# A change to a kernel

A Trainium2 kernel in Tile. Each change is traced through the code before it is run; then its result is given, and at the end why.

## The inputs

From the reference program:

~~~python
D_MODEL = 1024
BATCH = 1
SEQ = 512
DEPTH = 4
CHUNK = 64
QBLOCK = 128
ROPE_THETA = 10000.0
EPS = 1e-6
N_MIXERS = 3
N_A = (DEPTH + 2) // 3
N_B = (DEPTH + 1) // 3
N_C = DEPTH // 3
A_WIDTH = D_MODEL
CONV_WIDTH = 3
B_HEADS = 16
B_HEAD_DIM = 64
B_WIDTH = B_HEADS * B_HEAD_DIM
IDX_HEADS = 8
IDX_DIM = 64
IDX_ROPE_DIM = 32
TOPK_MAX = 256
B_IN_COLS = 4 * B_WIDTH + IDX_HEADS * IDX_DIM + IDX_DIM + IDX_HEADS
C_HEADS = 16
C_Q_LORA = 384
C_KV_LORA = 256
C_NOPE = 64
C_ROPE = 32
C_V = 64
C_QK = C_NOPE + C_ROPE
C_WIDTH = C_HEADS * C_V
C_IN_COLS = C_Q_LORA + C_KV_LORA + C_ROPE + C_WIDTH
DEPTH_2 = 1
CTX_LEN = 256
GRID_W = 64
NA_HEADS = 8
HEAD_DIM = 64
NA_WIDTH = NA_HEADS * HEAD_DIM
NA_WIN_ROWS = 8
NA_WIN_COLS = 16
GM_GROUPS = 8
GM_CHUNK = 128
GM_WIDTH = D_MODEL // 2
GM_GROUP_DIM = GM_WIDTH // GM_GROUPS
PEER_HEADS = 8
PEER_N_KEYS = 128
PEER_EXPERTS = PEER_N_KEYS * PEER_N_KEYS
PEER_TOPK = 16
PEER_QDIM = 256
PEER_HALF = PEER_QDIM // 2
PEER_BLOCK = 128
def setup_inputs(seed=0):
    out = dict(first_inputs(seed))
    for name, value in second_inputs(seed + 1).items():
        if name != "x":
            out[name + "_2"] = value
    return out
def setup_inputs(seed=0):
    import zlib
    import numpy as np
    out = dict(_drawn_inputs(seed))
    spreads = {}
    factors = {'a_conv_b': 2.838,
     'b_norm': 4.298,
     'b_q_norm': 8.0,
     'b_k_norm': 8.0,
     'c_norm': 8.0,
     'c_q_lat_norm': 8.0,
     'c_kv_lat_norm': 8.0,
     'c_q_norm': 8.0,
     'c_k_norm': 8.0,
     'ctx_2': 8.0,
     'c_ctx_2': 5.755,
     'ada_b_2': 4.896,
     'norm1_g_2': 28.963,
     'norm2_g_2': 200.0,
     'na_rpb_2': 200.0,
     'gm_ln_g_2': 200.0,
     'gm_bs_2': 64.0,
     'w_proj_a_2': 3.868,
     'final_g_2': 180.287,
     'peer_u_2': 2.773}
    for name, (base, spread) in spreads.items():
        noise = np.random.default_rng([zlib.crc32(name.encode()), seed]).standard_normal(out[name].shape)
        drawn = base * np.exp(spread * noise) if base else spread * noise
        out[name] = __import__('jax').numpy.asarray(drawn.astype(out[name].dtype))
    for name, factor in factors.items():
        out[name] = (out[name] * factor).astype(out[name].dtype)
    return out
~~~

## The kernel

This version passes the check below. Parts that the changes do not touch are left out, as marked.

~~~python
import itertools
import numpy as np
from contextlib import ExitStack, contextmanager
import concourse.bacc as bacc
import concourse.bass as bass
import concourse.tile as tile
from concourse import bass_utils, mybir
from concourse._compat import with_exitstack
F32 = mybir.dt.float32
F32R = mybir.dt.float32r
I32 = mybir.dt.int32
U32 = mybir.dt.uint32
AF = mybir.ActivationFunctionType
OP = mybir.AluOpType
# ... lines 15 to 17 left out
KD = 8
S = 512
NT = 4
# ... lines 21 to 29 left out
TD = 3
ND = 320
HALF = 64
# ... lines 33 to 35 left out
class Stream:
# ... lines 37 to 40 left out
        self.units, self.pos, self.loaded, self.split = units, 0, 0, 0
        self.al, self.asp = ahead_load, ahead_split
        self.r, self.hl = {}, {}
# ... lines 44 to 48 left out
            t = pool.tile([128, ap.shape[1]], F32, name="wraw")
# ... lines 50 to 54 left out
    def _split(self, upto):
        nc = self.nc
        while self.split < min(self.loaded, upto):
# ... lines 58 to 60 left out
            h = self.hi.tile([128, n], F32R, name="whi")
# ... lines 62 to 65 left out
            else:
                nc.vector.tensor_tensor(l, t, h.bitcast(F32), OP.subtract)
            self.hl[self.split] = (h, l)
            self.split += 1
    def next(self, key):
        assert self.units[self.pos][0] == key, (self.units[self.pos][0], key)
        self.pos += 1
        self.pump()
        return self.hl.pop(self.pos - 1)
@with_exitstack
def program(ctx, tc, A, out, upto=99, dbg=None):
    nc = tc.nc
    V, SC, G, PE = nc.vector, nc.scalar, nc.gpsimd, nc.tensor
    dbg = dbg or {}
    const = ctx.enter_context(tc.tile_pool(name="const", bufs=1))
    bigp = ctx.enter_context(tc.tile_pool(name="big", bufs=5))
    wraw = ctx.enter_context(tc.tile_pool(name="wraw", bufs=2))
    whi = ctx.enter_context(tc.tile_pool(name="whi", bufs=4))
    wlo = ctx.enter_context(tc.tile_pool(name="wlo", bufs=4))
    sm = ctx.enter_context(tc.tile_pool(name="sm", bufs=2))
    w2 = ctx.enter_context(tc.tile_pool(name="w2", bufs=8))
    psp = {}
    @contextmanager
    def layer_pools(l):
        g = 2 if l in (1, 2) else 3
        with tc.tile_pool(name=f"g{l}", bufs=g, space=PSUM) as psp["g"], tc.tile_pool(name=f"a{l}", bufs=8 - g, space=PSUM) as psp["a"]:
            with tc.tile_pool(name=f"layer{l}", bufs=1) as lp:
                yield lp
    dram = ctx.enter_context(tc.tile_pool(name="dram", bufs=1, space=bass.MemoryType.DRAM))
    def big(shape, dt, name):
        return bigp.tile(shape, dt, name=name, tag="big")
    def bank(shape=(128, S), pool="a"):
        return psp[pool].tile(list(shape), F32, name="bank" + pool, tag="bank" + pool)
    def gbank():
        return bank(pool="g")
    def tmp(shape, dt=F32, name="w2"):
        return w2.tile(shape, dt, name=name, tag="w2")
    ldp = ctx.enter_context(tc.tile_pool(name="ld", bufs=2))
    def loaded(src, shape=(128, S), pool=None):
        t = pool.tile(list(shape), F32, name="z") if pool else ldp.tile(list(shape), F32, name="ld", tag="ld")
        nc.sync.dma_start(t, src)
        return t
    units = []
    def plan(name, order=None):
        a = A[name]
        n = a.shape[0]
        for i in (order if order is not None else range(n)):
            units.append(((name, i), a[i]))
    plan("a_in0")
# ... lines 115 to 132 stand in the diff
    for m in range(NT):
        plan("w_k", [m])
        plan("w_v", [m])
    plan("w_g")
    for m in range(NT):
        for name in ("w_k", "w_v", "w_q"):
            plan(name, [m])
        plan("w_gates", [m - 1] if m else [])
    plan("w_gates", list(range(3, 16)))
    plan("w_p")
    plan("w_out")
    for m in range(0, 16, 2):
        plan("p_wq", [m, m + 1])
        if m >= 16 - 2 * EARLY:
            plan("p_u", [m // 2 - 8 + EARLY])
    plan("p_u", list(range(EARLY, AHEAD + MORE)))
    for i in range(128):
        plan("p_v", [i])
        if MORE <= i < 128 - AHEAD:
            plan("p_u", [i + AHEAD])
    W = Stream(nc, (wraw, whi, wlo), units, 4, 2)
    gains = const.tile([128, 53], F32, name="gains")
    nc.sync.dma_start(gains, A["gains"])
    x0 = big([128, KD, S], F32, "X")
    for n in range(4):
        nc.sync.dma_start(x0[:, 2 * n:2 * n + 2], A["xT"][:, 2 * n:2 * n + 2])
        if n < 2:
            W.al = n + 1
            W.pump()
    ident = const.tile([128, 128], F32, name="ident")
    nc.sync.dma_start(ident, A["ident"])
# ... lines 164 to 167 left out
    W.al = 4
    accp = ctx.enter_context(tc.tile_pool(name="acc", bufs=1))
    def rsqrt(v, n, name):
        y = sm.tile([128, n], F32, name="rs_y" + name)
        t = sm.tile([128, n], F32, name="rs_t" + name)
        V.tensor_scalar(y.bitcast(I32), v.bitcast(I32), -0.5, 1597463007.0, OP.mult, OP.add)
        for _ in range(3):
# ... lines 175 to 178 left out
    class Normed:
# ... lines 180 to 200 left out
        def form(self, k, ts=slice(None)):
# ... lines 202 to 207 left out
        def finish(self, row=True):
            nt = self.n // 128
            ps = bank()
            for t in range(nt):
                PE.matmul(ps[:, t:t + 1], self.acc[:, t * 128:(t + 1) * 128], ones, start=True, stop=True)
            v = sm.tile([128, nt], F32, name="nv")
            V.tensor_scalar(v, ps[:, :nt], 1.0 / D, EPS, OP.mult, OP.add)
            self.r = rsqrt(v, nt, "n")
            if row:
                pr = bank()
                for t in range(nt):
                    PE.transpose(pr[:, t * 128:(t + 1) * 128], self.r[:, t:t + 1].to_broadcast([128, 128]), ident)
                self.row = self.sums[1] if self.sums else accp.tile([128, self.n], F32, name="row", tag="acc")
                SC.activation(self.row, pr[:, :self.n], AF.Copy)
    def gemm_t(ps, w, xh, xl, kk, o=0, ks=None):
        h, l = w
        for k in ks or range(kk):
            a, b = (x[:, o + k * 128:o + (k + 1) * 128] for x in (h, l))
            PE.matmul(ps, a, xh[:, k, :], start=k == 0, stop=False)
            PE.matmul(ps, a, xl[:, k, :], start=False, stop=False)
            PE.matmul(ps, b, xh[:, k, :], start=False, stop=k == kk - 1)
    def gemm_pair(keys, nrm, mix):
        ws, ps = [W.next(k) for k in keys], [gbank() for _ in keys]
# ... lines 231 to 234 left out
    def split(src, h, l, scale=None):
        SC.activation(h, src, AF.Copy)
        V.tensor_tensor(l, src, h.bitcast(F32), OP.subtract)
    def short_conv(j, nrm, after, lp, src, dst, side):
# ... lines 239 to 241 left out
        OH = big([128, KD, S], F32R, "OH")
        OL = big([128, KD, S], F32R, "OL")
        nrm.finish(row=True)
# ... lines 245 to 278 left out
    def out_proj(name, oh, ol, after, src, dst, gate=None):
        for m in range(KD):
            w = W.next((name, m))
            xo = loaded(src[:, m, :])
            ps = gbank()
            gemm_t(ps, w, oh, ol, KD)
            x = xo if dst[1] else dst[0][:, m, :]
            if gate is None:
                V.tensor_tensor(x, ps, xo, OP.add)
            else:
                V.scalar_tensor_tensor(x, ps, gate[:, m:m + 1], xo, OP.mult, OP.add)
            if after is not None:
                after.add(m, x)
            if dst[1]:
                nc.sync.dma_start(dst[0][:, m, :], x)
# ... lines 294 to 296 left out
    def row(name):
# ... lines 298 to 323 left out
    def rope_tables(lp, half, lo, g=None, scale=1.0, name="", tiles=None):
        c, s = tiles or (lp.tile([128, NT, 2 * half], F32, name=name + x) for x in "cs")
        for a in range(2):
            d, o = slice(a * half, (a + 1) * half), slice((1 - a) * half, (2 - a) * half)
            sg = -1.0 if a == 0 else 1.0
            if g is None:
                V.tensor_scalar(c[:, :, d], trig[:, 0, :, lo:lo + half], scale, None, OP.mult)
                V.tensor_scalar(s[:, :, d], trig[:, 1, :, lo:lo + half], sg * scale, None, OP.mult)
            else:
                V.scalar_tensor_tensor(c[:, :, d], trig[:, 0, :, lo:lo + half], scale,
                                       g[:, None, d].to_broadcast([128, NT, half]), OP.mult, OP.mult)
                V.scalar_tensor_tensor(s[:, :, d], trig[:, 1, :, lo:lo + half], sg * scale,
# ... lines 336 to 355 left out
    def gemm_n(keys, c, kqs, xh, xl, evac, nt=NT):
        us = [W.next(k) for k in keys]
        blocks = [(h[:, q * c:(q + 1) * c], l[:, q * c:(q + 1) * c]) for (h, l), n in zip(us, kqs) for q in range(n)]
        for t in range(nt):
            ps = gbank()[:, :c]
            for k, (wh, wl) in enumerate(blocks):
# ... lines 362 to 364 left out
                PE.matmul(ps, b, wh, start=False, stop=k == len(blocks) - 1)
            evac(t, ps)
    def gemm_m(key, n, xh, xl, scale, out):
        h, l = W.next(key)
        ps = gbank()
        for k in range(KD):
            a, b = (x[:, k * n:(k + 1) * n] for x in (h, l))
            PE.matmul(ps[:n], a, xh[:, k, :], start=k == 0, stop=False)
            PE.matmul(ps[:n], a, xl[:, k, :], start=False, stop=False)
            PE.matmul(ps[:n], b, xh[:, k, :], start=False, stop=k == KD - 1)
        x = tmp([128, S])
        SC.activation(x[:n], ps[:n], AF.Copy)
        p = bank()
        for t in range(NT):
# ... lines 379 to 389 stand in the diff
        PE.matmul(o, q[0][qs], k[0][ks], start=True, stop=False)
        PE.matmul(o, q[0][qs], k[1][ks], start=False, stop=False)
        PE.matmul(o, q[1][qs], k[0][ks], start=False, stop=True)
    def dots_pair(os, q, k, qs, ks):
        for i, (x, y) in enumerate(((0, 0), (0, 1), (1, 0))):
            for a, o in enumerate(os):
                p = slice(64 * a, 64 * a + 64)
                PE.matmul(o, q[x][p, qs], k[y][p, ks], start=i == 0, stop=i == 2)
    class Fixed:
        def __init__(self, pool, **tiles):
            self.pool, self.tiles = pool, {n: itertools.cycle(t) for n, t in tiles.items()}
        def tile(self, shape, dt, name, bufs):
            if name not in self.tiles:
                return self.pool.tile(shape, dt, name=name, bufs=bufs)
            return next(self.tiles[name])
    chunk_mask = const.tile([128, S], F32, name="chunk_mask")
    V.memset(chunk_mask, 0.0)
    V.memset(chunk_mask[0:64, S - 64:], BIG)
    def softmax(lg, mask, p, rs):
        mn = sm.tile([128, 1], F32, name="mn", bufs=8)
# ... lines 410 to 483 stand in the diff
        V.tensor_copy(w, rs.rearrange("p a t -> p t a")[:, :, :, None].to_broadcast([128, NT, 2, 64]))
        p = bank()
# ... lines 486 to 502 stand in the diff
        QS = big([128, 4096], F32, "QS")
        QI = QS[:, :2048].rearrange("p (t d) -> p t d", t=NT)
        ci, si = rope_tables(lp, 16, 32, tiles=[QS[:, o:o + 128].rearrange("p (t d) -> p t d", t=NT) for o in (3744, 3872)])
        KI = QS[:, 2048:2048 + 544].rearrange("p (t d) -> p t d", t=NT)
        nrm.finish()
        def ev_qi(c):
            def evac(t, ps):
                x = QI[:, t, c * 256:(c + 1) * 256]
                SC.activation(x, ps, AF.Copy, scale=nrm.r[:, t:t + 1])
# ... lines 512 to 514 left out
        def ev_ki(t, ps):
            SC.activation(KI[:, t, 64:], ps, AF.Copy, scale=nrm.r[:, t:t + 1])
# ... lines 517 to 523 left out
        ki = pair_t(lambda t: KI[:, t, :128])
        masks = {0: chunk_mask[:, S - 128:]}
        score = {1: QS[:, 2592:2848], 2: QS[:, 2848:3232], 3: QS[:, 3232:3744]}
        for m in range(4):
            qi = pair_t(lambda t: QI[:, t, m * 128:(m + 1) * 128])
            for t in range(1, NT):
                n = 128 * (t + 1)
                for a in range(2):
                    h, pp = 2 * m + a, slice(64 * a, 64 * a + 64)
                    ps = bank()
                    dots(ps[:, :n], qi, ki, (pp, slice(t * 128, t * 128 + 128)), (pp, slice(0, n)))
                    rl = tmp([128, n])
                    SC.activation(rl, ps[:, :n], AF.Relu)
                    if h == 0:
                        V.tensor_scalar(score[t], rl, wi[:, t, h:h + 1], None, OP.mult)
                    else:
                        V.scalar_tensor_tensor(score[t], rl, wi[:, t, h:h + 1], score[t], OP.mult, OP.add)
        def topk(t):
            n = 128 * (t + 1)
            x = score[t]
            V.memset(x[0:64, n - 64:n], -3.0e38)
            for _ in range(16):
                m8 = sm.tile([128, 8], F32, name="m8")
# ... lines 547 to 549 left out
            masks[t] = x
        def project(s_):
            qk = []
            for j, (name, c, s) in enumerate((("q2", cq, sq_), ("k2", ck, sk))):
                ss = sm.tile([128, NT, 4], F32, name=f"ss{j}")
                x4 = lp.tile([128, NT, 256], F32, name=name, bufs=2)
                def evac(t, ps):
                    q2 = tmp([128, 4, 64])
                    SC.activation(x4[:, t], ps, AF.Copy, scale=nrm.r[:, t:t + 1])
                    SC.activation(q2.rearrange("p h d -> p (h d)"), ps, AF.Square, scale=nrm.r[:, t:t + 1])
                    V.tensor_reduce(ss[:, t], q2, AX.X, OP.add)
# ... lines 561 to 570 stand in the diff
            for i in range(2):
                for j, (x4, ss, c, s) in enumerate(qk):
                    h2 = slice(2 * i, 2 * i + 2)
                    x = x4.rearrange("p t (h d) -> p t h d", d=64)[:, :, h2]
                    rms = sm.tile([128, NT, 2], F32, name="rms")
                    V.tensor_scalar(rms, ss[:, :, h2], 1.0 / 64, EPS, OP.mult, OP.add)
                    r = rsqrt(rms.rearrange("p t h -> p (t h)"), 8, "h").rearrange("p (t h) -> p t h", h=2)
                    if j == 0:
                        f = r.rearrange("p t h -> p h t")
                        V.tensor_copy(rq[:, 0, h2], f)
                        V.tensor_scalar(rq[:, 1, h2], f, -1.0, None, OP.mult)
                    else:
                        V.tensor_tensor(x, x, r[:, :, :, None].to_broadcast([128, NT, 2, 64]), OP.mult)
# ... lines 584 to 608 stand in the diff
        topk(2)
# ... lines 610 to 616 stand in the diff
        CH, CL = C1[:, :5], C2[:, :5]
        cq, sq_ = rope_tables(lp, 16, 32, row("c_q")[:, 64:], -float(np.float32(96 ** -0.5)), "mq")
        ck, sk = rope_tables(lp, 16, 32, row("c_k")[:, 64:], 1.0, "mk")
        qg, gg = (lp.tile([96, 1], F32, name=n) for n in ("qg", "gg"))
        V.memset(gg, 1.0)
        for t, n in ((qg, "c_q"), (gg, "c_k")):
            nc.sync.dma_start(t[:64], A["rows"][0, ROWS[n][0]:ROWS[n][0] + 64, None])
        V.scalar_tensor_tensor(gg[:64], qg[:64], -float(np.float32(96 ** -0.5)), gg[:64], OP.mult, OP.mult)
        fac = lp.tile([128, 2, NT], F32, name="fac")
        nrm.finish()
        lat_ps = bank()
        for i, (m0, m1) in enumerate(((0, 3), (3, 5))):
            acc = tmp([128, S])
            for m in range(m0, m1):
                w = W.next(("c_lat", m))
                ps = gbank()
                gemm_t(ps, w, nrm.h, nrm.l, KD)
                g = gains[:, 32 + m:33 + m]
                SC.activation(CH[:, m], ps, AF.Copy, scale=g)
                V.scalar_tensor_tensor(CL[:, m], ps, g, CH[:, m].bitcast(F32), OP.mult, OP.subtract)
# ... lines 637 to 644 left out
        v8 = sm.tile([128, 2, NT], F32, name="v8")
        r2 = sm.tile([128, NT], F32, name="r2x")
        V.tensor_tensor(r2, nrm.r, nrm.r, OP.mult)
        for i, n in enumerate((384, 256)):
# ... lines 649 to 652 left out
        KR = lp.tile([128, NT, 32], F32, name="KR")
        kr2 = lp.tile([128, NT], F32, name="kr2")
        def ev_kr(t, ps):
            SC.activation(KR[:, t], ps, AF.Copy, scale=nrm.r[:, t:t + 1])
            q2 = sm.tile([128, 32], F32, name="krq")
            SC.activation(q2, KR[:, t], AF.Square, accum_out=kr2[:, t:t + 1])
            rope(KR[:, t, None, :], ck[:, t], sk[:, t], 16, 1)
        gemm_m(("c_kr", 0), 32, nrm.h, nrm.l, nrm.r, ev_kr)
        def project(g):
# ... lines 662 to 668 stand in the diff
                SC.activation(Q[:, t].rearrange("p h d -> p (h d)"), ps, AF.Copy, scale=fac[:, 0, t:t + 1])
                SC.activation(q2.rearrange("p h d -> p (h d)"), ps, AF.Square, scale=fac[:, 0, t:t + 1])
                V.tensor_reduce(ss[:, 0, t], q2, AX.X, OP.add)
            gemm_n([("c_uqa", g), ("c_uqb", g)], 384, (2, 1), CH[:, 0:3], CL[:, 0:3], ev_q)
            yield
            def ev_kv(t, ps):
                f = fac[:, 1, t:t + 1]
                ps = ps.rearrange("p (h d) -> p h d", d=128)
                q2 = tmp([128, 4, 64])
                SC.activation(q2, ps[:, :, :64], AF.Square, scale=f)
# ... lines 679 to 687 stand in the diff
            yield
            s_ = ss.rearrange("p a t h -> p (a t h)")
            V.tensor_scalar(s_, s_, 1.0 / 96, EPS, OP.mult, OP.add)
            r = rsqrt(s_, 32, "h").rearrange("p (a t h) -> p a t h", a=2, t=NT)
            V.tensor_copy(rq[:, 0], r[:, 0].rearrange("p t h -> p h t"))
            V.tensor_scalar(rq[:, 1], rq[:, 0], -1.0, None, OP.mult)
            for i in range(2):
                h2 = slice(2 * i, 2 * i + 2)
                def rb(a, n):
                    return r[:, a, :, h2, None].to_broadcast([128, NT, 2, n])
                rope4(Q[:, :, h2, 64:], cq, sq_, 16, 2)
                kn = K[:, :, h2, :64]
# ... lines 700 to 737 stand in the diff
    def conditions(n):
        cbs = big([128, 2, D], F32, "cbs")
        for i, c in enumerate(("c", "c_ctx")[:n]):
            nc.sync.dma_start(cbs[:, i], A[c].to_broadcast([128, D]))
            SC.activation(cbs[:, i], cbs[:, i], AF.Silu)
        return cbs
    def ada_part(lp, n):
        w = lp.tile([128, D], F32, name="adaw", bufs=2)
        nc.sync.dma_start(w, A["ada_w"][n])
        c, k = divmod(n, KD)
        if c < 2:
            half = sm.tile([128, 2], F32, name="half")
# ... lines 750 to 766 left out
    def ctx_norm():
        raw = big([128, KD + 2, 256], F32, "ctx")
        nc.sync.dma_start(raw[:, :KD], A["ctxT"])
        HC = big([128, 2, KD, 256], F32R, "HC")
# ... lines 771 to 774 left out
        n.finish()
# ... lines 776 to 778 left out
    def second(nrm, after, lp, src, dst):
        def ctx_keys(w):
            pc = gbank()
            gemm_t(pc[:, :256], w, hc[0].h, hc[0].l, KD)
            CK = lp.tile([128, 2, 256], F32R, name="nck", bufs=NT)
            split(pc[:, :256], CK[:, 0], CK[:, 1])
            return CK
        def ctx_values(w):
# ... lines 787 to 793 left out
            CV = lp.tile([128, 256], F32, name="ncv", bufs=NT)
# ... lines 795 to 854 left out
        def project(m):
            KK, QQ = (lp.tile([128, 2, S], F32R, name=n, bufs=2) for n in ("kk", "qq"))
            VV = lp.tile([128, S], F32, name="vv", bufs=2)
            CK, CV = ctx[m]
            done[m] = [*((x[:, 0], x[:, 1]) for x in (QQ, KK)), VV, (CK[:, 0], CK[:, 1]), CV]
            w = W.next(("w_k", m))
            ps = gbank()
            gemm_t(ps, w, nrm.h, nrm.l, KD)
            x = cols_first(ps)
            for lo, n, to in ((56, 8, 0), (0, 56, 64)):
                h, l = (KK[:, i, to:to + 8 * n].rearrange("p (c r) -> p c r", r=8) for i in range(2))
                split(x[:, lo:lo + n], h, l)
            yield
            w = W.next(("w_v", m))
            ps = gbank()
            gemm_t(ps, w, nrm.h, nrm.l, KD)
            x = cols_first(ps)
            vt = tmp([128, S])
            for lo, n, to in ((56, 8, 0), (0, 56, 64)):
                SC.activation(vt[:, to:to + 8 * n].rearrange("p (c r) -> p c r", r=8), x[:, lo:lo + n], AF.Copy)
            p = bank()
            for b in range(NT):
                PE.transpose(p[:, b * 128:(b + 1) * 128], vt[:, b * 128:(b + 1) * 128], ident)
            SC.activation(VV, p, AF.Copy)
            yield
            w = W.next(("w_q", m))
            ps = gbank()
            gemm_t(ps, w, nrm.h, nrm.l, KD)
            x = cols_first(ps)
            h, l = (QQ[:, i].rearrange("p (c r) -> p c r", r=8) for i in range(2))
            SC.activation(h, x, AF.Copy, scale=0.125)
            V.scalar_tensor_tensor(l, x, 0.125, h.bitcast(F32), OP.mult, OP.subtract)
            yield
        bias = [lp.tile([128, S], F32, name=f"bias{i}") for i in range(2)]
# ... lines 889 to 891 left out
        done, P, rs, y = {}, {}, {}, {}
        def first(m, cb):
            QQ, KK, _, CK, _ = done[m]
            if cb == 0:
                rs[m] = sm.tile([128, 2, NT], F32, name="rs")
                P[m] = []
            lgs, qs = [bank(), bank()], slice(cb * 128, cb * 128 + 128)
            dots_pair([x[:, :256] for x in lgs], QQ, CK, qs, slice(0, 256))
            if cb < 3:
                dots_pair([x[:, 256:] for x in lgs], QQ, KK, qs, slice(cb * 128, cb * 128 + 256))
            else:
                dots_pair([x[:, 256:384] for x in lgs], QQ, KK, qs, slice(384, 512))
                dots_pair([x[:, 384:] for x in lgs], QQ, KK, qs, slice(0, 128))
            ps = [lp.tile([128, S], F32, name="np", bufs=4), tmp([128, S])]
            for a in range(2):
                bt = bias[count[0] % 2]
                count[0] += 1
                nc.sync.dma_start(bt[:, 256:], A["na_bias"][(2 * m + a) * 4 + cb])
                softmax(lgs[a], bt, ps[a], rs[m][:, a, cb:cb + 1])
            P[m].append(ps)
        def turned(m, j):
            _, _, VV, _, CV = done[m]
            if j < 2:
                cols = [(cb, j * 128) for cb in range(NT)]
                use = [(CV, j, (0, 512), (0, 512))]
            elif j == 2:
                cols = [(0, 256), (3, 384), (1, 384), (2, 256)]
                use = [(VV, 0, (0, 128), (0, 128)), (VV, 0, (384, 512), (128, 256)), (VV, 2, (128, 384), (256, 512))]
            else:
                cols = [(0, 384), (1, 256), (2, 384), (3, 256)]
                use = [(VV, 1, (0, 256), (0, 256)), (VV, 3, (256, 512), (256, 512))]
            turn = []
            for a in range(2):
                pt = bank()
                for i, (cb, c) in enumerate(cols):
                    PE.transpose(pt[:, i * 128:(i + 1) * 128], P[m][cb][a][:, c:c + 128], ident)
                turn.append(next(pts))
                if a:
                    V.tensor_copy(turn[a], pt)
                else:
                    SC.activation(turn[a], pt, AF.Copy)
            return use, turn
        def weighed(po, j, use, turn):
            for n, (v, b, o, c) in enumerate(use):
                for a in range(2):
                    d = b * 128 + 64 * a
                    PE.matmul(po[64 * a:64 * a + 64, slice(*o)], v[:, d:d + 64], turn[a][:, slice(*c)], start=j == 0,
                              stop=j == 3 and n == len(use) - 1)
        def second_(m):
            po, todo = gbank(), []
# ... lines 942 to 948 left out
            def finish():
                V.tensor_tensor(y_, y_, sums_inverse(rs.pop(m)), OP.mult)
                split(y_.rearrange("p (c r) -> p c r", r=8), cols_first(YS[0][:, 0, m]), cols_first(YS[0][:, 1, m]))
            return finish
        for _ in project(0):
# ... lines 954 to 959 left out
        def branch_gates(n):
# ... lines 961 to 963 left out
            s_ = tmp([128, S])
            SC.activation(s_, ps, AF.Sigmoid)
            nc.sync.dma_start(sg[n // 8, n % 8], s_)
        finish = None
        for m in range(NT):
            others = project(m + 1) if m + 1 < NT else iter(())
# ... lines 970 to 975 left out
            finish = second_(m)
# ... lines 977 to 982 left out
        for m in range(KD):
            w = W.next(("w_p", m))
            t_ = []
            for i in range(2):
                s_ = loaded(sg[i, m])
# ... lines 988 to 994 left out
    def peer(nrm, lp):
        W.more = lp
# ... lines 997 to 1001 left out
        NG = ND // 32
# ... lines 1003 to 1015 left out
        def s_part():
# ... lines 1017 to 1021 left out
            sg[i] = ldp.tile([128, ND], F32, name="park", tag="ld") if wait else sg_tile(i)
# ... lines 1023 to 1028 left out
        gate = lp.tile([128, 128], F32, name="gate")
# ... lines 1030 to 1034 left out
        bs, be = (lp.tile([128, 8, 16], F32, name=f"best{i}") for i in range(2))
        def choose(t, part=8):
            g = gate if t >= TD else lp.tile([128, 128], F32, name="g", tag="g")
            def candidates(h0):
# ... lines 1039 to 1042 left out
                for src, o in ((val[:, t, hs], cs[:, hs]), (ixf, ce[:, hs])):
                    at = 0
# ... lines 1045 to 1077 left out
        for m in range(16):
# ... lines 1079 to 1081 left out
            qs, keys = tmp([128, S]), loaded(A["p_keys"][m], (128, 128))
# ... lines 1083 to 1145 left out
        def gates():
            ready, steps = [], []
            for n in range(ND // 4):
                t, r = n // 32, n % 8
                if n % 32 == 0:
                    steps = []
                    if t < TD - 1:
                        g, steps = choose(t + 1)
                        steps.append(lambda g=g: columns(g))
                        if t == TD - 2:
                            steps.append(lambda g=g: halves(g))
                if r == 0:
                    st = big([128, 128, 32], F32, "stage")
                while len(ready) + n < min(n + 1 + LOOK, ND // 4):
                    ready.append(marks(len(ready) + n))
                oj, oi = ready.pop(0)
                ps = bank([128, 4, 128])
                for a in range(4):
                    PE.matmul(ps[:, a], oj[:, a], oi[:, a], start=True, stop=True)
                SC.activation(st[:, :, r * 4:r * 4 + 4], ps.rearrange("p t i -> p i t"), AF.Copy)
                if steps and r:
                    steps.pop(0)()
                if len(sg) < AHEAD + MORE - 6 and r in S_AT:
                    s_part()
                if r == 7:
                    to = gsp[:, :, n // 8] if n // 8 < NG - 1 else gsl
                    SC.dma_start(to.rearrange("c p x -> p c x"), st.rearrange("p (c i) t -> p c (i t)", i=4))
            assert not steps
            return st
# ... lines 1175 to 1189 left out
        _, steps = choose(TD)
        def hidden(two):
            for a in range(2):
                p = bank([128, 512])
                xs = [x[:, 4 * a:4 * a + 4, ND:ND + HALF] if two else x[:, 4 * a:4 * a + 4, ND + HALF:] for x in (nrm.h, nrm.l)]
                if two:
# ... lines 1196 to 1198 left out
                    xs = [y.rearrange("p k a t -> p k (a t)") for y in twice]
# ... lines 1200 to 1225 left out
        po = [[gbank() if b + 2 * a < 3 else bank() for b in range(2)] for a in range(TD)]
        def value_part(a, i, wx, w):
            ts = slice(a * 128, a * 128 + 128)
            parts = [x[:, ts] for x in wx[:2]] if a < TD - 1 else wx[2:]
            for b in range(2):
                ds = slice(b * 512, b * 512 + 512)
# ... lines 1232 to 1247 left out
        def final(t):
            y = big([128, 2, D], F32, "y")
            nc.sync.dma_start(y[:, 0], x4[t])
            for b in range(2):
                ds = slice(b * 512, b * 512 + 512)
                src = po[t][b] if t < TD else ysum[:, ds]
                if t == TD - 1:
                    SC.activation(y[:, 1, ds], src, AF.Copy)
                    src = bank()
# ... lines 1257 to 1269 left out
        step, used, held, fetched = 0, 0, [], []
# ... lines 1271 to 1350 left out
    nrm = Normed(gain(0))
# ... lines 1352 to 1355 left out
    for l in range(min(upto, 5)):
        after = Normed(gain(l + 1)) if l < 3 else None
        if l == 3:
            after = Normed(modg[:, 0], ada[:, 0])
        if l == 4:
            after = Normed(modg[:, 2], ada[:, 3])
        if l + 1 == upto and dbg:
            dst = (list(dbg.values())[0], True)
        elif l < 3:
            dst = (xd[l + 1], True)
        else:
            dst = (big([128, KD, S], F32, "X"), False)
        with layer_pools(l) as lp:
            layers[l](nrm, after, lp, xd[l], dst)
        nrm = after
# ... lines 1371 to 1475 left out
~~~

## The check

Each version is built for the chip and then run in the instruction-level simulator with its race detector on. The run must end, and the outputs must be finite and agree with the reference within bounds. A version can fail by a data race, a semaphore race, a deadlock, NaN or inf, wrong values, a read of memory that it has not written, or a refusal by the build. The simulator fills memory that was never written with NaN and refuses most reads of bytes that still belong to an earlier tile. Tile gives a tile its slot at its first write; tiles of one tag take their slots in the order in which the code first writes them, while other ready work may be reordered; a deadlock over slots is found when the kernel is built. The race detector takes semaphore waits and drains, with what follows from them, as order. Queue order serves between TensorE's matmuls and transposes, except in the row-tile case below; on another engine it does not order a compute instruction's write after an earlier compute instruction's read, whatever the distance. It also counts as data races, when nothing orders them, two engines on one PSUM bank and 32-partition quadrant, reads included; two matmuls from different row tiles of one tiling mode into one bank and quadrant; and two Pool instructions in which different Q7 cores both read or both write the same 16 partitions, the cores being counted from each operand's start partition. A wait on an engine's compute instruction covers its earlier compute instructions. Most reads of SBUF or PSUM bytes last written under another tensor's name are refused, padding included.

## Change 1, to the kernel above

~~~diff
--- before.py
+++ after.py
@@ -115,18 +115,19 @@
     plan("a_out0")
     plan("b_qi")
     plan("b_ki")
-    plan("b_z")
+    plan("b_z", list(range(4)))
     for s_ in range(4):
         for c in range(3):
             plan("b_in", [(4 * c + s_) * 2 + u for u in range(2)])
+    plan("b_z", list(range(4, 8)))
     plan("b_out")
     plan("c_lat")
     plan("c_kr")
-    plan("c_z")
-    for s_ in range(4):
-        plan("c_uqa", [s_])
-        plan("c_uqb", [s_])
-        plan("c_ukv", [s_])
+    for m in range(-1, KD):
+        if m < 6 and m % 2 == 0 or m < 0:
+            for name in ("c_uqa", "c_uqb", "c_ukv"):
+                plan(name, [m // 2 + 1])
+        plan("c_z", [m] if m >= 0 else [])
     plan("c_out")
     plan("a_in1")
     plan("a_out1")
@@ -379,11 +380,11 @@
             PE.transpose(p[:, t * n:(t + 1) * n], x[:n, t * 128:(t + 1) * 128], ident[:n, :n])
         for t in range(NT):
             out(t, p[:, t * n:(t + 1) * n])
-    def pair_t(src):
+    def pair_t(src, to=None):
         p = bank()
         for t in range(NT):
             PE.transpose(p[:, t * 128:(t + 1) * 128], src(t), ident)
-        h, l = tmp([128, S], F32R), tmp([128, S], F32R)
+        h, l = to or (tmp([128, S], F32R), tmp([128, S], F32R))
         split(p, h, l)
         return h, l
     def dots(o, q, k, qs, ks):
@@ -410,74 +411,79 @@
         V.tensor_tensor_reduce(p, lg, mask, 1.0, 0.0, OP.add, OP.max, mn)
         V.tensor_scalar(mn, mn, -1.0, None, OP.mult)
         SC.activation(p, p, AF.Exp, bias=mn, accum_out=rs)
-    def scores(at, q, k, qs, f, masks, rs):
-        banks = [bank() for _ in range(3)]
-        lg = {3: banks[0], 2: banks[1][:, :384], 0: banks[1][:, 384:], 1: banks[2][:, :256]}
-        P = {}
-        mn = sm.tile([128, NT], F32, name="mn4")
-        for t in lg:
-            dots(lg[t], q, k, (qs, slice(t * 128, t * 128 + 128)), (qs, slice(0, 128 * (t + 1))))
-        for t in lg:
-            P[t] = at.tile([128, 128 * (t + 1)], F32, name=f"p{t}", bufs=2)
-            V.tensor_tensor_reduce(P[t], lg[t], masks[t], 1.0, 0.0, OP.add, OP.min, mn[:, t:t + 1])
-        V.tensor_tensor(mn, mn, f[:, 0], OP.mult)
-        for t in lg:
-            SC.activation(P[t], P[t], AF.Exp, scale=f[:, 1, t:t + 1], bias=mn[:, t:t + 1], accum_out=rs[:, t:t + 1])
-        return P
-    def values(at, po, P, vh, vl):
-        todo = []
-        for n, blocks in enumerate(((0,), (1, 3), (2,), ())):
-            if blocks:
-                pt = bank()
-                at_, use = 0, []
-                for b in blocks:
+    def attention(at, parts, dot, v, factor, z, masks, OH, OL, others):
+        P, rs, mn, todo = {}, {}, {}, []
+        def score(m, t):
+            if t == NT - 1:
+                rs[m] = sm.tile([128, 2, NT], F32, name="rs")
+                mn[m] = sm.tile([128, 2, NT], F32, name="mn8")
+            n = 128 * (t + 1)
+            lgs = [bank()[:, :n] for _ in range(2)]
+            dot(m, lgs, t)
+            for a in range(2):
+                P[m, a, t] = at.tile([128, n], F32, name=f"p{t}", bufs=2)
+                V.tensor_tensor_reduce(P[m, a, t], lgs[a], masks[t], 1.0, 0.0, OP.add, OP.min, mn[m][:, a, t:t + 1])
+            if t == 0:
+                f = factor(m)
+                V.tensor_tensor(mn[m], mn[m], f[:, 0], OP.mult)
+                for u in (0, 1, 3, 2):
+                    for a in range(2):
+                        p = P[m, a, u]
+                        SC.activation(p, p, AF.Exp, scale=f[:, 1, a, u:u + 1], bias=mn[m][:, a, u:u + 1],
+                                      accum_out=rs[m][:, a, u:u + 1])
+        def turned(m, n):
+            out = []
+            for a in range(2):
+                pt, at_, use = bank(), 0, []
+                for b in ((0,), (1, 3), (2,))[n]:
                     use.append((b, at_))
                     for t in range(b, NT):
-                        PE.transpose(pt[:, at_:at_ + 128], P[t][:, b * 128:(b + 1) * 128], ident)
+                        PE.transpose(pt[:, at_:at_ + 128], P[m, a, t][:, b * 128:(b + 1) * 128], ident)
                         at_ += 128
-                h, l = (at.tile([128, at_], F32R, name=f"{x}{n}", bufs=2) for x in "hl")
-                split(pt[:, :at_], h, l)
-                todo.append((use, h, l))
-            if len(todo) > 1 or not blocks:
-                use, h, l = todo.pop(0)
-                for b, o in use:
-                    c = slice(o, o + 128 * (NT - b))
-                    PE.matmul(po[:, b * 128:], vh(b), h[:, c], start=b == 0, stop=False)
-                    PE.matmul(po[:, b * 128:], vh(b), l[:, c], start=False, stop=False)
-                    PE.matmul(po[:, b * 128:], vl(b), h[:, c], start=False, stop=b == 2)
-    def attention(at, lp, parts, v, sz, masks, OH, OL, hook):
-        P, rs, y = {}, {}, {}
-        def first(m, a):
-            if a == 0:
-                rs[m] = sm.tile([128, 2, NT], F32, name="rs")
-            P[m, a] = scores(at, *ops.pop((m, a)), masks, rs[m][:, a])
-        def second(m, a):
-            if a == 0:
-                y[m] = lp.tile([128, S], F32, name="y")
-            r = slice(64 * a, 64 * a + 64)
-            po = bank()
-            vh, vl = (x[:, :, m % 2 * 128:m % 2 * 128 + 128] for x in v(m))
-            values(at, po, P.pop((m, a)), lambda b: vh[:, b], lambda b: vl[:, b])
-            SC.activation(y[m][r], po[r], AF.Copy)
-            if a == 1:
-                z = loaded(sz[m], pool=lp)
-                V.tensor_tensor(z, z, sums_inverse(rs.pop(m)), OP.mult)
-                V.tensor_tensor(z, y.pop(m), z, OP.mult)
-                split(z, OH[:, m, :], OL[:, m, :])
-        heads = [(m, a) for m in range(KD) for a in range(2)]
-        ops = {}
-        for n in range(-2, len(heads)):
-            if n + 2 < len(heads):
-                ops[heads[n + 2]] = parts(*heads[n + 2])
-            if 0 <= n + 1 < len(heads):
-                first(*heads[n + 1])
-            if n >= 0:
-                second(*heads[n])
-            hook(n)
-    def spare_of(OH, OL):
-        def at(g):
-            return [x[:, 6 - g % 2 * 2:8 - g % 2 * 2].rearrange("p a (t d) -> p (a t) d", d=256) for x in (OH, OL)]
-        return at
+                x = at.tile([128, at_], F32, name=f"t{n}", bufs=2)
+                if a:
+                    V.tensor_copy(x, pt[:, :at_])
+                else:
+                    SC.activation(x, pt[:, :at_], AF.Copy)
+                out.append(x)
+            return use, out
+        def weighed(m, po, use, xs):
+            for b, o in use:
+                for a in range(2):
+                    d = m % 2 * 128 + 64 * a
+                    PE.matmul(po[64 * a:64 * a + 64, b * 128:], v(m)[:, b, d:d + 64], xs[a][:, o:o + 128 * (NT - b)],
+                              start=b == 0, stop=b == 2)
+        def finish(m, y):
+            x = z(m)
+            V.tensor_tensor(x, x, sums_inverse(rs.pop(m)), OP.mult)
+            V.tensor_tensor(x, y, x, OP.mult)
+            split(x, OH[:, m, :], OL[:, m, :])
+        def finish_last():
+            if todo:
+                finish(*todo.pop())
+        parts(0)
+        for t in (3, 2, 1, 0):
+            score(0, t)
+        for m in range(KD):
+            nxt = m + 1 if m + 1 < KD else None
+            if nxt:
+                parts(nxt)
+            finish_last()
+            for f in others(m):
+                f()
+            ts = [lambda t=t: score(nxt, t) for t in (3, 2, 1, 0)] if nxt else []
+            po, use = gbank(), []
+            for n in range(4):
+                if n < 3:
+                    use.append(turned(m, n))
+                if ts:
+                    ts.pop(0)()
+                if n:
+                    weighed(m, po, *use.pop(0))
+            y = tmp([128, S])
+            SC.activation(y, po, AF.Copy)
+            todo.append((m, y))
+        finish_last()
     def sums_inverse(rs):
         V.reciprocal(rs, rs)
         w = tmp([128, NT, 2, 64])
@@ -486,17 +492,13 @@
         for t in range(NT):
             PE.transpose(p[:, t * 128:(t + 1) * 128], w[:, t].rearrange("p a d -> p (a d)"), ident)
         return p
-    def gates_out(name, nrm):
-        sz = dram.tile([KD, 128, S], F32, name=name)
-        for m in range(KD):
-            w = W.next((name, m))
-            ps = gbank()
-            gemm_t(ps, w, nrm.h, nrm.l, KD)
-            z = tmp([128, S])
-            V.tensor_tensor(z, ps, nrm.row, OP.mult)
-            SC.activation(z, z, AF.Silu)
-            nc.sync.dma_start(sz[m], z)
-        return sz
+    def gate_of(name, nrm, m, z):
+        w = W.next((name, m))
+        ps = gbank()
+        gemm_t(ps, w, nrm.h, nrm.l, KD)
+        V.tensor_tensor(z, ps, nrm.row, OP.mult)
+        SC.activation(z, z, AF.Silu)
+        return z
     def dsa(nrm, after, lp, src, dst):
         cq, sq_ = rope_tables(lp, 32, 0, row("b_q"), -0.125, "rq")
         ck, sk = rope_tables(lp, 32, 0, row("b_k"), 1.0, "rk")
@@ -561,10 +563,9 @@
                 gemm_n([("b_in", (4 * j + s_) * 2 + u) for u in range(2)], 256, (4, 4), nrm.h, nrm.l, evac)
                 qk.append((x4, ss, c, s))
                 yield
-            v = spare(s_) if s_ < 3 else [lp.tile([128, NT, 256], F32R, name=f"v{x}") for x in "hl"]
+            v = lp.tile([128, NT, 256], F32, name="v", bufs=2)
             def evac(t, ps):
-                SC.activation(v[0][:, t], ps, AF.Copy, scale=nrm.r[:, t:t + 1])
-                V.scalar_tensor_tensor(v[1][:, t], ps, nrm.r[:, t:t + 1], v[0][:, t].bitcast(F32), OP.mult, OP.subtract)
+                SC.activation(v[:, t], ps, AF.Copy, scale=nrm.r[:, t:t + 1])
             gemm_n([("b_in", (8 + s_) * 2 + u) for u in range(2)], 256, (4, 4), nrm.h, nrm.l, evac)
             rq = sm.tile([128, 2, 4, NT], F32, name="rq", bufs=3)
             done[s_] = qk[0][0], qk[1][0], v, rq
@@ -584,25 +585,31 @@
                     rope4(x, c, s, 32, 2)
                 yield
         cur = {}
-        def parts(m, a):
+        def parts(m):
             s_, i = divmod(m, 2)
-            if a == 0:
-                q, k = done[s_][:2]
-                ds = slice(128 * i, 128 * i + 128)
-                cur[m] = pair_t(lambda t: q[:, t, ds]), pair_t(lambda t: k[:, t, ds])
-            return (*cur[m], slice(64 * a, 64 * a + 64), done[s_][3][:, :, 2 * i + a])
-        def hook(n):
-            if n in (2, 6):
-                step[0] = project((n + 6) // 4)
-            next(step[0], None)
-        step = [iter(())]
-        done = {}
-        at = Fixed(lp, p3=[QS[:, :512], QS[:, 512:1024]], p2=[QS[:, 1024:1408], QS[:, 1408:1792]],
-                   p1=[QS[:, 1792:2048], QS[:, 2048:2304]], p0=[QS[:, 2304:2432], QS[:, 2432:2560]])
-        sz = gates_out("b_z", nrm)
+            ds = slice(128 * i, 128 * i + 128)
+            cur[m] = [pair_t(lambda t: x[:, t, ds], [lp.tile([128, S], F32R, name=n + y) for y in "hl"])
+                      for n, x in zip("qk", done[s_])]
+        def dot(m, lgs, t):
+            dots_pair(lgs, *cur[m], slice(t * 128, t * 128 + 128), slice(0, 128 * (t + 1)))
+        def z_of(m):
+            return late[m] if m in late else loaded(sz[m])
+        def gate(m):
+            late[m] = gate_of("b_z", nrm, m, ldp.tile([128, S], F32, name="ld", tag="ld"))
+        def others(m):
+            if m in (0, 3):
+                step[0] = project(2 + m // 3)
+            n = (1, 1, 2, 2, 2, 0, 0, 0)[m]
+            return [lambda: next(step[0]) for _ in range(n)] + ([lambda: gate(m)] if m > 3 else [])
+        step, done, late = [None], {}, {}
+        QSP = {"p3": (0, 512), "p2": (1024, 384), "p1": (1792, 256), "p0": (2304, 128)}
+        at = Fixed(lp, **{n: [QS[:, o + j * w:o + (j + 1) * w] for j in range(2)] +
+                          [lp.tile([128, w], F32, name=f"{n}{j}") for j in range(2)] for n, (o, w) in QSP.items()})
+        sz = dram.tile([4, 128, S], F32, name="b_z")
+        for m in range(4):
+            nc.sync.dma_start(sz[m], gate_of("b_z", nrm, m, tmp([128, S])))
         OH = big([128, KD, S], F32R, "OH")
         OL = big([128, KD, S], F32R, "OL")
-        spare = spare_of(OH, OL)
         for _ in project(0):
             pass
         topk(1)
@@ -610,7 +617,8 @@
         topk(3)
         for _ in project(1):
             pass
-        attention(at, lp, parts, lambda m: done[m // 2][2], sz, masks, OH, OL, hook)
+        attention(at, parts, dot, lambda m: done[m // 2][2], lambda m: done[m // 2][3][:, :, m % 2 * 2:m % 2 * 2 + 2], z_of,
+                  masks, OH, OL, others)
         out_proj("b_out", OH, OL, after, src, dst)
     def mla(nrm, after, lp, src, dst):
         C1, C2 = (big([128, 8, S], F32R, n) for n in ("CH", "CL"))
@@ -662,7 +670,7 @@
             qk = QK[:, :3072] if g % 2 else lp.tile([128, 3072], F32, name="mqk")
             qk = qk.rearrange("p (a t h d) -> p a t h d", a=2, t=NT, h=4)
             Q, K = qk[:, 0], qk[:, 1]
-            v = spare(g) if g < 3 else [x[:, 0:2].rearrange("p a (t d) -> p (a t) d", d=256) for x in (CH, CL)]
+            v = lp.tile([128, NT, 256], F32, name="v", bufs=2)
             ss = sm.tile([128, 2, NT, 4], F32, name="ssm")
             def ev_q(t, ps):
                 q2 = tmp([128, 4, 96])
@@ -679,9 +687,7 @@
                 V.tensor_reduce(ss[:, 1, t], q2, AX.X, OP.add)
                 V.tensor_scalar(ss[:, 1, t], ss[:, 1, t], kr2[:, t:t + 1], None, OP.add)
                 SC.activation(K[:, t, :, :64], ps[:, :, :64], AF.Copy, scale=f)
-                vh, vl = (x[:, t].rearrange("p (h d) -> p h d", d=64) for x in v)
-                SC.activation(vh, ps[:, :, 64:], AF.Copy, scale=f)
-                V.scalar_tensor_tensor(vl, ps[:, :, 64:], f, vh.bitcast(F32), OP.mult, OP.subtract)
+                SC.activation(v[:, t].rearrange("p (h d) -> p h d", d=64), ps[:, :, 64:], AF.Copy, scale=f)
             gemm_n([("c_ukv", g)], 512, (2,), CH[:, 3:5], CL[:, 3:5], ev_kv)
             rq = sm.tile([128, 2, 4, NT], F32, name="rq", bufs=3)
             done[g] = Q, K, v, rq
@@ -700,38 +706,45 @@
                 V.tensor_tensor(kn, kn, rb(1, 64), OP.mult)
                 V.tensor_tensor(K[:, :, h2, 64:], KR[:, :, None, :].to_broadcast([128, NT, 2, 32]), rb(1, 32), OP.mult)
                 yield
-        def parts(m, a):
+        cur = {}
+        def parts(m):
             g, i = divmod(m, 2)
-            out = []
-            for j, x in enumerate(done[g][:2]):
-                p = bank()
-                for t in range(NT):
-                    PE.transpose(p[:96, t * 128:(t + 1) * 128], x[:, t, 2 * i + a], ident)
-                h, l = (lp.tile([128, S], F32R, name="qk", bufs=8) for _ in range(2))
-                if j == 0:
-                    split(p[:96], h[:96], l[:96])
-                else:
-                    SC.activation(h[:96], p[:96], AF.Copy, scale=gg)
-                    V.scalar_tensor_tensor(l[:96], p[:96], gg, h[:96].bitcast(F32), OP.mult, OP.subtract)
-                out.append((h, l))
-            return (*out, slice(0, 96), done[g][3][:, :, 2 * i + a])
-        def hook(n):
-            if n in (-2, 2, 6):
-                step[0] = project((n + 6) // 4)
-            next(step[0], None)
-        step = [iter(())]
-        done = {}
+            for a in range(2):
+                out = []
+                for j, x in enumerate(done[g][:2]):
+                    p = bank()
+                    for t in range(NT):
+                        PE.transpose(p[:96, t * 128:(t + 1) * 128], x[:, t, 2 * i + a], ident)
+                    h, l = next(qk), next(qk)
+                    if j == 0:
+                        split(p[:96], h[:96], l[:96])
+                    else:
+                        SC.activation(h[:96], p[:96], AF.Copy, scale=gg)
+                        V.scalar_tensor_tensor(l[:96], p[:96], gg, h[:96].bitcast(F32), OP.mult, OP.subtract)
+                    out.append((h, l))
+                cur[m, a] = out
+        def dot(m, lgs, t):
+            for a in range(2):
+                dots(lgs[a], *cur[m, a], (slice(0, 96), slice(t * 128, t * 128 + 128)), (slice(0, 96), slice(0, 128 * (t + 1))))
+        def gate(m):
+            gates[m] = gate_of("c_z", nrm, m, ldp.tile([128, S], F32, name="ld", tag="ld"))
+        def others(m):
+            if m % 2 == 0 and m < 6:
+                step[0] = project(m // 2 + 1)
+            return [lambda: next(step[0], None) for _ in range(4)] + [lambda: gate(m)]
+        step, done, gates = [iter(())], {}, {}
         masks = {t: chunk_mask[:, S - 128 * (t + 1):] for t in range(NT)}
         QK = big([128, 4096], F32, "QK")
-        at = Fixed(lp, p3=[QK[:, 3072:3584], QK[:, 3584:]], h2=[C1[:, 5, :256], C1[:, 6, :256]], l2=[C1[:, 5, 256:], C1[:, 6, 256:]],
-                   h0=[C1[:, 7], C2[:, 5]], l0=[C2[:, 6], C2[:, 7]])
-        sz = gates_out("c_z", nrm)
+        at = Fixed(lp, p3=[QK[:, 3072:3584], QK[:, 3584:], *(lp.tile([128, S], F32, name=f"p3{j}") for j in range(2))],
+                   **{f"p{t}": [lp.tile([128, 128 * (t + 1)], F32, name=f"p{t}{j}") for j in range(4)] for t in range(3)})
+        qk = itertools.cycle([C[:, k] for C in (C1, C2) for k in (5, 6, 7)] +
+                             [lp.tile([128, S], F32R, name=f"qk{j}") for j in range(2)])
         OH = big([128, KD, S], F32R, "OH")
         OL = big([128, KD, S], F32R, "OL")
-        spare = spare_of(OH, OL)
         for _ in project(0):
             pass
-        attention(at, lp, parts, lambda m: done[m // 2][2], sz, masks, OH, OL, hook)
+        attention(at, parts, dot, lambda m: done[m // 2][2], lambda m: done[m // 2][3][:, :, m % 2 * 2:m % 2 * 2 + 2],
+                  gates.get, masks, OH, OL, others)
         out_proj("c_out", OH, OL, after, src, dst)
     ada = const.tile([128, 6, KD], F32, name="ada")
     adac = const.tile([128, 2, KD], F32, name="adac")
~~~

### Trace

**Step 1. Hunks in order.**
- Plan: `b_z` is cut into 0–3 before `b_in` and 4–7 after it; `c_z` is interleaved with `c_uqa/c_uqb/c_ukv`.
- `pair_t`: the caller may give the two F32R outputs.
- `scores/values` and the old `attention` go. The new `attention` handles two heads per m: P in `at` slots, `t0..t2` tiles, one `po` from the "g" banks, `y` from tag w2, gates through `z(m)`.
- `gates_out` becomes `gate_of`, which writes a given tile.
- dsa: `v` is one F32 lp tile with bufs=2; q/k splits go to lp tiles; four P slots per t; gates 4–7 are formed in "ld" tiles.
- mla: `v` likewise; q/k come from a cycle over C1, C2 columns 5–7 plus two lp tiles; all eight gates move into the attention loop, in "ld" tiles; OH/OL no longer hold v.

**Step 2. Does the weight order match `assert self.units[self.pos][0] == key` in dsa?**
- Gates 0–3 come first, then project(0) and project(1). Each project has four yields: after q, after k, after i=0 (with v's gemm before it) and after i=1.
- `n = (1, 1, 2, 2, 2, 0, 0, 0)[m]` gives project(2) 1+1+2 = 4 nexts at m=0..2, and project(3) 2+2 at m=3,4. No StopIteration is reached.
- project(3)'s v weights are taken at m=4 before `gate(4)`, so b_z 4..7 follow all b_in. parts(4) is called at m=3, after project(2) is complete; parts(6) at m=5, after project(3). This matches.

**Step 3. Does it match in mla?**
- The plan gives u0 at m=-1, u1 then z0 at m=0, z1 at m=1, u2 then z2 at m=2, z3, u3 then z4, then z5, z6, z7.
- The code runs project(0), then others(0) drives project(1) by four nexts and gate(0), others(1) gate(1), others(2) project(2) and gate(2). The orders agree.

**Step 4. Are the new matmuls legal and ordered?**
- `dots_pair(lgs, ...)` writes from row tiles 0–63 and 64–127, but into two separate `bank()` tiles, so into two banks.
- `weighed` writes `po[64 * a:64 * a + 64, b * 128:]`: two column tiles on disjoint quadrants of one bank. The Trainium skill's PSUM page says `first_mm` clears bits over the bank for the quadrants written only, so a=1's start does not touch a=0's sums.
- Blocks run 0, 1, 3, 2. b=0 covers all 512 columns with start, the others add, and b=2 is last. Both operands, `v` and `xs[a]`, are F32. This is sound.

**Step 5. P slots.**
- `score(0)` takes cycle entries 0,1; score(1) takes 2,3 during m=0; score(2) takes 0,1 during m=1, when turned(0,·) has been issued. Four entries suffice.
- The QS ranges end at 2560, below score[1] at 2592. QI and KI lie under them but were consumed earlier, and QS is one tensor, so the overlaps are tracked.
- `turned` makes two tiles of name t{n} with bufs=2; both are consumed by `weighed` before the next m.

**Step 6. dsa's "ld" and "big" tags.**
- At m=5, finish(4) reads late[4] before gate(5) writes its tile. One gate is live at a time.
- QS, OH and OL take three big slots. If nrm.h and nrm.l take two, that makes five, which `bufs=5` holds even with late gates. dsa's OH and OL need nothing from nrm's release.

**Step 7. mla's "big" tag: who holds the five slots when OH is first written?**
- `C1, C2 = (big(...))` are two; `QK = big([128, 4096])` is a third, first written by score(0) through p3. C1 and C2 hold CH/CL for project(1..3) and the q/k cycle, and QK holds P, so all three live until late in attention.
- nrm.h and nrm.l are read by `gemm_t(ps, w, nrm.h, nrm.l, KD)` in gate_of. Where they are allocated is left out (lines 180 to 200). Each is [128, 8, 512] in 4-byte words, 16 KiB per partition.
- Could they lie outside big? Big is 80 KiB; wraw 8, whi 16, wlo 16, w2 16, ld 4, chunk_mask 2: 142 KiB. dsa's lp adds x4 16, tables 4, q/k 8, v 8, P 10, t 10: 56 KiB, giving 198. Another 32 would give 230, over the roughly 208 KiB the SBUF page allows. Removing this change's net growth of about 4 KiB still leaves 226, so the earlier, passing version could not have held them elsewhere either. They are big tiles.
- So C1, C2, nrm.h, nrm.l and QK fill all five, and OH must have a slot from one of them. The removed `sz = gates_out("c_z", nrm)` ended nrm's reads before OH and OL were written. That ordering is gone.

**Step 8. Can reordering free nrm before OH's first write?**
- OH is first written by `split(x, OH[:, m, :], OL[:, m, :])` in finish(0), in the m=1 pass. nrm.h is free only after gate(7).
- gate(0) writes ld tile A and gate(1) writes B. gate(2) needs a third "ld" tile, with `bufs=2`, so it needs A or B released.
- A is gate 0, and its last readers are the split's activation and subtraction into OH[:,0] and OL[:,0]; B's are those of finish(1), into OH[:,1] and OL[:,1]. Either activation waits for OH's slot, which waits for the last accesses of one of the five: the m=6 pass for C1, C2 and QK, gate(7) for nrm, and both come behind gate(2).
- Cycle: OH slot → release of one of the five → the m=6 pass or gate(7) → gate(2) → A's or B's release → finish(0) or finish(1) → OH slot. The other ready work, project(2) or scores, releases none of C1, C2, QK, nrm: they all have later accesses. No order breaks it.

**Step 9. Weighing.** The dsa side holds up: weight order, banks and slots close. Space grows by about 4 KiB per layer; constants are partly left out, so a refusal for space stays possible but is not shown. The mla slot cycle holds on every schedule, and slots are assigned as the kernel is built, ahead of any simulated access. The forecast is a deadlock over the "big" and "ld" slots, found at build.

Verdict before the run: it deadlocks (chance of passing: 6 in 100).

### Result

The version deadlocked.

~~~text
DeadlockException: Deadlock detected!
Tile OH_6514 (needed by I-7116, InstActivation from kernel.py::237) is waiting for a slot of tag 'big' of pool 'big' (bufs=5); all of that tag's slots are held by CH_6167, CL_6168, QK_6497, XH_1874, XL_1875.
Tile ld_7453 (needed by I-7485, InstTensorTensor from kernel.py::499) is waiting for a slot of tag 'ld' (without tag= or offset=, a tile's tag is its name) of pool 'ld' (bufs=2); all of that tag's slots are held by ld_6944, ld_7118.
Tile whi_7873 (needed by I-7874, InstActivation from kernel.py::62) is waiting for a slot of tag 'whi' (without tag= or offset=, a tile's tag is its name) of pool 'whi' (bufs=4); all of that tag's slots are held by whi_7456, whi_7630, whi_7805, whi_7811.
Tile bankg_7661 (needed by I-7712, InstMatmult from kernel.py::454) is waiting for a slot of tag 'bankg' (without tag= or offset=, a tile's tag is its name) of pool 'g2' (bufs=2); all of that tag's slots are held by bankg_7460, bankg_7634.
Tile wraw_7871 (needed by I-7872, InstDMACopy from kernel.py::50) is waiting for a slot of tag 'wraw' (without tag= or offset=, a tile's tag is its name) of pool 'wraw' (bufs=2); all of that tag's slots are held by wraw_7803, wraw_7809.
If the tiles on a line above must be live at the same time, raise bufs= for their tag or give some of them another tag.
  line 1484, in kernel: with tile.TileContext(nc) as tc:
~~~

## Trying a fix

Steps 7 and 8 found it. OH_6514 waits behind CH_6167, CL_6168, QK_6497, XH_1874 and XL_1875; ld_7453 is gate(2)'s tile behind ld_6944 and ld_7118. The products need storage outside "big" until gate(7): a DRAM tile, split afterwards.

~~~diff
--- before.py
+++ after.py
@@ -412,5 +412,5 @@
         V.tensor_scalar(mn, mn, -1.0, None, OP.mult)
         SC.activation(p, p, AF.Exp, bias=mn, accum_out=rs)
-    def attention(at, parts, dot, v, factor, z, masks, OH, OL, others):
+    def attention(at, parts, dot, v, factor, z, masks, keep, others):
         P, rs, mn, todo = {}, {}, {}, []
         def score(m, t):
@@ -458,5 +458,5 @@
             V.tensor_tensor(x, x, sums_inverse(rs.pop(m)), OP.mult)
             V.tensor_tensor(x, y, x, OP.mult)
-            split(x, OH[:, m, :], OL[:, m, :])
+            keep(m, x)
         def finish_last():
             if todo:
@@ -619,5 +619,5 @@
             pass
         attention(at, parts, dot, lambda m: done[m // 2][2], lambda m: done[m // 2][3][:, :, m % 2 * 2:m % 2 * 2 + 2], z_of,
-                  masks, OH, OL, others)
+                  masks, lambda m, x: split(x, OH[:, m, :], OL[:, m, :]), others)
         out_proj("b_out", OH, OL, after, src, dst)
     def mla(nrm, after, lp, src, dst):
@@ -734,4 +734,5 @@
             return [lambda: next(step[0], None) for _ in range(4)] + [lambda: gate(m)]
         step, done, gates = [iter(())], {}, {}
+        sy = dram.tile([KD, 128, S], F32, name="c_y")
         masks = {t: chunk_mask[:, S - 128 * (t + 1):] for t in range(NT)}
         QK = big([128, 4096], F32, "QK")
@@ -745,5 +746,7 @@
             pass
         attention(at, parts, dot, lambda m: done[m // 2][2], lambda m: done[m // 2][3][:, :, m % 2 * 2:m % 2 * 2 + 2],
-                  gates.get, masks, OH, OL, others)
+                  gates.get, masks, lambda m, x: nc.sync.dma_start(sy[m], x), others)
+        for m in range(KD):
+            split(loaded(sy[m]), OH[:, m, :], OL[:, m, :])
         out_proj("c_out", OH, OL, after, src, dst)
     ada = const.tile([128, 6, KD], F32, name="ada")
~~~

finish(0) now ends in a DMA, so gate(2) gets its "ld" tile while nrm stays live. OH and OL are first written after gate(7), when nrm's two slots come free. On-chip space is unchanged; DRAM grows by one tile. The reload depends on tracked DRAM writes, as dsa's sz does. The main remaining risk is a second fault in the rewritten attention that the deadlock hid, such as a race or a numeric bound. Chance of passing: 80 in 100.

The patched version passed the check.

The run confirms that the build no longer deadlocks and that the outputs agree; the patched version was not run on a chip. It cures the fault and keeps the gates in the loop. It gives up splitting into OH and OL during `mla`'s attention, and adds a DRAM round trip. "The products need storage outside "big"" is too strong: keeping the gates in DRAM and forming them earlier could serve too. `dsa` needs no mending.

## Why change 1 failed

A slot is taken at the first write and given back only after the tile's last use; that is the stated Tile behaviour, and the counts come from the code. A loop that still reads its inputs may therefore not wait for those inputs' slots where its later reads come behind the waiting write, as they did here through the two "ld" tiles. Before the change, `gates_out("c_z", nrm)` stood ahead of every write of OH and OL and kept its results in DRAM, so no gate waited for a `finish`.

On a chip. The build stops while the instructions are being ordered, so no program exists and nothing reaches a chip.

The trace in hindsight. The forecast was right, and step 8 decided it. The cycle of steps 7 and 8 holds. Step 7 inferred nrm's placement from a space count, its lines being left out, and its 142 KiB assumes 1024-wide weight tiles; the printed holders of "big" settle the placement. Step 9's doubt about space did not come true in the patched version, which builds with the same new `mla` tiles in `lp`. Its pass also agrees with steps 2 to 6: the patch leaves alone the weight order of both layers, the new matmuls, the P slots and `dsa`'s order of work.

To carry over. When a producer is moved into a loop beside its consumer, list the slots its inputs hold and who else needs them. Check that its last run can finish before the consumer's first write takes such a slot, counting the bufs of the tiles that carry results between them.
